# A change to a kernel

A Trainium2 kernel in Tile for eight cores. Each change is traced through the code before it is run; then its result is given, and at the end why.

## The inputs

From the reference program:

~~~python
D_MODEL = 1024
BATCH = 1
SEQ = 256
DEPTH = 2
N_A = DEPTH // 2
N_B = DEPTH - N_A
FOX_HEADS = 16
FOX_HEAD_DIM = D_MODEL // FOX_HEADS
DIFF_HEADS = 8
DIFF_HEAD_DIM = D_MODEL // (2 * DIFF_HEADS)
DIFF_V_DIM = 2 * DIFF_HEAD_DIM
N_EXPERTS = 16
N_GROUPS = 4
EXPERTS_PER_GROUP = N_EXPERTS // N_GROUPS
TOP_K = 2
D_EXPERT = 512
Q_BLOCK = 128
DEEPNORM_ALPHA = (2 * DEPTH) ** 0.25
DEEPNORM_BETA = (8 * DEPTH) ** -0.25
LN_EPS = 1e-5
NEG_INF = -1e30
kernel_name = "yoco_fox_diffattn_grouped_moe_deepnorm_adaln"
~~~

The reference program's inputs, by name, type and shape, before any split over the cores:

~~~text
x: bfloat16 [1, 256, 1024]
c: bfloat16 [1, 1024]
ada_w: bfloat16 [2, 1024, 6144]
ada_b: bfloat16 [2, 6144]
ln_attn_g: bfloat16 [2, 1024]
ln_attn_b: bfloat16 [2, 1024]
ln_ffn_g: bfloat16 [2, 1024]
ln_ffn_b: bfloat16 [2, 1024]
fox_w_in: bfloat16 [1, 1024, 3088]
fox_b_f: bfloat16 [1, 16]
fox_w_o: bfloat16 [1, 1024, 1024]
kv_ada_w: bfloat16 [1024, 2048]
kv_ada_b: bfloat16 [2048]
kv_w: bfloat16 [1024, 2048]
diff_w_q: bfloat16 [1, 1024, 1024]
diff_lambda: bfloat16 [1, 4, 64]
diff_norm_g: bfloat16 [1, 128]
diff_w_o: bfloat16 [1, 1024, 1024]
router_w: bfloat16 [1024, 16]
router_b: bfloat16 [16]
moe_w_gate: bfloat16 [2, 16, 1024, 512]
moe_w_up: bfloat16 [2, 16, 1024, 512]
moe_w_down: bfloat16 [2, 16, 512, 1024]
~~~

## The kernel

This version passes the check below. Lines that stand in the diff are not repeated here, as marked.

~~~python
import math
import ml_dtypes
import numpy as np
import concourse.bass as bass
# ... lines 5 to 10 stand in the diff
GROUPS = [list(range(8))]
EIGHT = ("core_a", "core_b", "hbm")
ALPHA = (2 * 2) ** 0.25
EPS = 1e-5
LAM_INIT = 0.8 - 0.6 * math.exp(-0.3 * 1)
def input_shard_spec():
    return {
        "c": (None, EIGHT),
        "ada_w": (None, EIGHT, None),
        "kv_ada_w": (EIGHT, None),
        "fox_w_o": (None, EIGHT, None),
        "diff_w_q": (None, None, EIGHT),
        "diff_w_o": (None, EIGHT, None),
        "moe_w_gate": (None, EIGHT, None, None),
        "moe_w_up": (None, EIGHT, None, None),
        "moe_w_down": (None, EIGHT, None, None),
    }
def _consts():
    i = np.arange(128)
    ident = np.eye(128, dtype=np.float32)
    tri = (i[:, None] <= i[None, :]).astype(np.float32)
    neg = np.where(i[None, :] <= i[:, None], 0.0, -1e30).astype(np.float32)
    sel = np.zeros((2, 128, 224), np.float32)
    for t2 in range(2):
        for p in range(128):
            sel[t2, p, 96 + t2 * 16 + p % 16] = 1.0
    ones = np.ones((128, 128), np.float32)
    cb = np.concatenate([ident, tri, ones, neg, sel[0], sel[1]], axis=1)
    blk = (i[:, None] % 32 == i[None, :] % 32).astype(np.float32) / 1024.0
    cf = np.concatenate([blk, ident], axis=1).astype(np.float32)
    slopes = 2.0 ** (-8.0 * np.arange(1, 9) / 8)
    kb = (slopes[:, None] * np.arange(256)[None, :]).astype(np.float32)
    return cb.astype(ml_dtypes.bfloat16), cf, kb.astype(ml_dtypes.bfloat16)
def kernel(tc, ins, outs):
    nc = tc.nc
    out = outs[0]
    cb_np, cf_np, kb_np = _consts()
    cb_d = nc.inline_tensor(cb_np, name="cst_b")
# ... lines 49 to 55 stand in the diff
        tc.sbuf_pool(name="b4", bufs=6) as B4,
        tc.psum_pool(name="ps", bufs=4) as PS,
        tc.psum_pool(name="pa", bufs=4) as PA,
    ):
        def sb(name, shape, dt=F32, tag=None):
            return P.tile(shape, dt, name=name, tag=tag or name)
        def b4(name, shape, dt=BF):
            return B4.tile(shape, dt, name=name, tag="b4")
        def wk(tag, shape, dt=F32):
            return W.tile(shape, dt, name=tag, tag=tag)
        def ps(shape, dt=F32):
            return PS.tile(shape, dt, name="ps", tag="ps")
# ... lines 68 to 153 stand in the diff
        ones = cb[:, 256:384]
        neg = cb[:, 384:512]
        selw = [cb[:, 512:736], cb[:, 736:960]]
        blk = cf[:, 0:128]
# ... lines 158 to 170 stand in the diff
        nc.tensor.transpose(prmT_ps[:, 0:112], prm[0:112, :], ident[0:112, 0:112])
        adab = sb("adab", [128, 112])
        V.tensor_copy(adab[:], prmT_ps[:, 0:112])
        prmT2 = ps([128, 256], BF)
        nc.tensor.transpose(prmT2[:, 0:128], prm2[:], ident)
        lnc = sb("lnc", [128, 65])
        V.tensor_copy(lnc[:], prmT2[:, 0:65])
        modc = sb("modc", [128, 112])
        def ada(pieces, base, name):
            n = sum(p.shape[1] // 128 for p in pieces)
            pt = ps([128, n, 2])
            j = 0
            for piece in pieces:
                for q in range(piece.shape[1] // 128):
# ... lines 185 to 191 stand in the diff
                inc = cc.remote_dma_broadcast_einops(ev[:], mine[:], remote_sem=r, repeat="R p f -> S p R f")
                cc.wait_inc(r, inc, acquire=[ev[:]])
# ... lines 194 to 205 stand in the diff
            xp = pa([128, 4, 256], BF)
            for kk in range(4):
                k = half * 4 + kk
                for t in range(2):
                    nc.tensor.transpose(xp[:, kk, t * 128:t * 128 + 128], xs[:, t, k * 128:k * 128 + 128], ident)
            for kk in range(4):
                k = half * 4 + kk
                if k % 2 == 0:
# ... lines 214 to 224 stand in the diff
            for k in range(8):
                mm(pv[:], lhsT=hT[:, k, t * 128:t * 128 + 128], rhs=wv[:, k, :], start=(k == 0), stop=(k == 7))
            V.tensor_add(fz[:, t, :], pv[:, 128:130], bfx[:])
            for h in range(2):
                S.copy(vz[:, t, h, 64 * h:64 * h + 64], pv[:, 64 * h:64 * h + 64])
        pq = ps([128, 256])
        for k in range(8):
            mm(pq[:], lhsT=wq[:, k, :], rhs=hT[:, k, :], start=(k == 0), stop=(k == 7))
        S.mul(qT[:], pq[:], 0.125)
        pk = ps([128, 256])
        for k in range(8):
            mm(pk[:], lhsT=wk_[:, k, :], rhs=hT[:, k, :], start=(k == 0), stop=(k == 7))
        for h in range(2):
            V.tensor_copy(kz[64 * h:64 * h + 64, h, :], pk[64 * h:64 * h + 64, :])
        fa = sb("fa", [128, 2, 2])
        S.activation(fa[:], fz[:], ACT.Abs)
        S.activation(fa[:], fa[:], ACT.Exp, scale=-1.0)
# ... lines 242 to 262 stand in the diff
                pl = ps([128, 256])
                mm(pl[:, 0:n], lhsT=qT[:, t * 128:t * 128 + 128], rhs=kz[:, h, 0:n], start=True, stop=False)
                mm(pl[:, t * 128:n], lhsT=ident, rhs=neg, start=False, stop=False)
                for j in range(2):
                    if t == 0:
                        mm(pl[:, 0:128], lhsT=nlh[:, j, 0, h:h + 1].to_broadcast([128, 128]), rhs=tri, start=False, stop=(j == 1))
                    else:
                        mm(pl[:, 0:256], lhsT=nlh[:, j, 0, h:h + 1].to_broadcast([128, 128]), rhs=tri_ones, start=False, stop=False)
                        mm(pl[:, 128:256], lhsT=nlh[:, j, 1, h:h + 1].to_broadcast([128, 128]), rhs=tri, start=False, stop=(j == 1))
# ... lines 272 to 279 stand in the diff
                mm(po[:, t * 128:t * 128 + 128], lhsT=vz[:, kt, h, :], rhs=PT[:, t, h, kt, :], start=(i == 0), stop=(i == len(lst) - 1))
# ... lines 281 to 291 stand in the diff
                    ex[:, j], hl[:, j, :].rearrange("p (g c) -> p c g", c=2).unsqueeze(3).to_broadcast([128, 2, 4, 32])
                )
            pr = ps([128, 256])
            for c in range(2):
                for j in range(n):
                    mm(pr[:, c * 128:c * 128 + 128], lhsT=ex[:, j, c].rearrange("p g t -> p (g t)"), rhs=ident, start=(j == 0), stop=(j == n - 1))
            r = sb(name, [128, 256], F32, name[:2])
            S.copy(r[:], pr[:])
            return r
        GA, LG, LB, GF, FG, FB, AF, BFc, X2s, X2b = {}, {}, {}, {}, {}, {}, {}, {}, {}, {}
        def prep_layer(l):
            t1 = sb(f"t1_{l}", [128, 8])
            V.tensor_scalar_add(t1[:], mcol(l, 2), 1.0)
            GA[l] = rows_from_cols(f"GA{l}", t1[:])
            t2 = sb(f"t2_{l}", [128, 8])
            V.tensor_scalar_add(t2[:], mcol(l, 5), 1.0)
            GF[l] = rows_from_cols(f"GF{l}", t2[:])
            t3 = sb(f"t3_{l}", [128, 8])
            V.tensor_scalar_mul(t3[:], lncol(0, l), ALPHA)
            LG[l] = rows_from_cols(f"LG{l}", t3[:])
            t4 = sb(f"t4_{l}", [128, 8])
            V.tensor_scalar_mul(t4[:], lncol(1, l), ALPHA)
            LB[l] = rows_from_cols(f"LB{l}", t4[:])
            if l == 0:
                t5 = sb(f"t5_{l}", [128, 8])
                V.tensor_scalar_mul(t5[:], lncol(2, l), ALPHA)
                FG[l] = rows_from_cols(f"FG{l}", t5[:])
                t6 = sb(f"t6_{l}", [128, 8])
                V.tensor_scalar_mul(t6[:], lncol(3, l), ALPHA)
                FB[l] = rows_from_cols(f"FB{l}", t6[:])
            else:
                FG[l] = rows_from_cols(f"FG{l}", lncol(2, l), exact=True)
                FB[l] = rows_from_cols(f"FB{l}", lncol(3, l), exact=True)
            s1 = sb(f"s1_{l}", [128, 8])
            V.tensor_scalar_add(s1[:], mcol(l, 4), 1.0)
            af = sb(f"af_{l}", [128, 8])
            V.tensor_mul(af[:], lncol(0, l), s1[:])
            bf_ = sb(f"bf_{l}", [128, 8])
            V.tensor_mul(bf_[:], lncol(1, l), s1[:])
            V.tensor_add(bf_[:], bf_[:], mcol(l, 3))
# ... lines 332 to 338 stand in the diff
                cc.wait_inc(r, inc, acquire=[rv[:]])
            py = ps([128, 256])
# ... lines 341 to 349 stand in the diff
            st = wk("st", [128, 2])
            V.scalar_tensor_tensor(z[:], z[:], 1.0, xa[:], op0=ALU.mult, op1=ALU.add, accum_out=st[:, 0:1])
            zj = wk("zj", [128, 256])
            S.activation(zj[:], z[:], ACT.Square, accum_out=st[:, 1:2])
            pst = ps([128, 2])
            mm(pst[:], lhsT=blk, rhs=st[:], start=True, stop=True)
            mn = wk("mn", [128, 2])
            V.tensor_copy(mn[:], pst[:])
            m2 = wk("m2", [128, 1])
            V.tensor_scalar(m2[:], mn[:, 0:1], mn[:, 0:1], -EPS, ALU.mult, ALU.add)
            V.scalar_tensor_tensor(m2[:], m2[:], -1.0, mn[:, 1:2], op0=ALU.mult, op1=ALU.add)
            nc.gpsimd.tensor_tensor(m2[:], m2[:], mhalf[:], op=ALU.pow)
            xn = sb(name + "_xn", [128, 256], F32, name[:2] + "xn")
            V.tensor_scalar(xn[:], z[:], mn[:, 0:1], m2[:], ALU.subtract, ALU.mult)
            return xn
        def transposed_affine(xn, a, b, name, dt):
            pt = ps([128, 2, 4, 32])
            for c in range(2):
                nc.tensor.transpose(pt[:, c].rearrange("p g t -> p (g t)"), xn[:, c * 128:c * 128 + 128], identf)
            av = a.rearrange("p (g c) -> p c g", c=2).unsqueeze(3).to_broadcast([128, 2, 4, 32])
            bv = b.rearrange("p (g c) -> p c g", c=2).unsqueeze(3).to_broadcast([128, 2, 4, 32])
            t = wk("taf", [128, 2, 4, 32])
            V.tensor_tensor(t[:], pt[:], av, op=ALU.mult)
            r = sb(name, [128, 2, 4, 32], dt, name[:2])
# ... lines 374 to 380 stand in the diff
                    ev[:].rearrange("p r c g t -> p r (c g t)"), src[:].rearrange("p c g t -> p (c g t)"),
                    remote_sem=r, repeat="R p f -> S p R f")
# ... lines 383 to 389 stand in the diff
            for src in (hh, hl):
                for k in range(8):
                    mm(pl[:], lhsT=src[:, k % 2, k // 2, :], rhs=rw[:, k, :], start=(i == 0), stop=(i == 15))
                    i += 1
            nm = wk("rnm", [32, 1])
            V.tensor_reduce(nm[:], pl[:], axis=AX.X, op=ALU.max, negate=True)
            ex = wk("rex", [32, 16])
            ssum = wk("rss", [32, 1])
            S.activation(ex[:], pl[:], ACT.Exp, bias=nm[:], accum_out=ssum[:])
            V.reciprocal(ssum[:], ssum[:])
            sel = wk("rsel", [32, 4, 2, 2])
            sel16 = sel[:].rearrange("p a b c -> p (a b c)")
            V.scalar_tensor_tensor(sel16, ex[:], ssum[:], rb[:], op0=ALU.mult, op1=ALU.add)
            M = wk("rM", [32, 4, 2])
            N = wk("rN", [32, 4, 2])
            V.tensor_tensor(M[:], sel[:, :, :, 0], sel[:, :, :, 1], op=ALU.max)
            V.tensor_tensor(N[:], sel[:, :, :, 0], sel[:, :, :, 1], op=ALU.min)
            t1 = wk("rt1", [32, 4])
            t2 = wk("rt2", [32, 4])
            n1 = wk("rn1", [32, 4])
            V.tensor_tensor(t1[:], M[:, :, 0], M[:, :, 1], op=ALU.max)
            V.tensor_tensor(t2[:], M[:, :, 0], M[:, :, 1], op=ALU.min)
            V.tensor_tensor(n1[:], N[:, :, 0], N[:, :, 1], op=ALU.max)
            V.tensor_tensor(t2[:], t2[:], n1[:], op=ALU.max)
            V.tensor_tensor(t1[:], t1[:], t2[:], op=ALU.add)
            gm = wk("rgm", [32, 1])
            V.tensor_reduce(gm[:], t1[:], axis=AX.X, op=ALU.max)
            V.tensor_scalar(t1[:], t1[:], gm[:], None, ALU.is_ge)
            mk = wk("rmk", [32, 4, 4])
            selg = sel[:].rearrange("p a b c -> p a (b c)")
            V.tensor_tensor(mk[:], selg, t2[:].unsqueeze(2).to_broadcast([32, 4, 4]), op=ALU.is_ge)
            V.tensor_tensor(mk[:], mk[:], t1[:].unsqueeze(2).to_broadcast([32, 4, 4]), op=ALU.mult)
            w = wk("rw_", [32, 16])
            ws = wk("rws", [32, 1])
            V.scalar_tensor_tensor(w[:], ex[:], 1.0, mk[:].rearrange("p a b -> p (a b)"), op0=ALU.mult, op1=ALU.mult, accum_out=ws[:])
            V.reciprocal(ws[:], ws[:])
            gt = sb(f"gt{l}", [32, 8, 2])
            V.tensor_scalar_mul(gt[:].rearrange("p s e -> p (s e)"), w[:], ws[:])
            gm_ = sb(f"gm{l}", [32, 8, 2])
            with tc.collective(replica_groups=GROUPS, shared_outs=[gm_[:]], sems=1, stream=f"gt{l}") as cc:
# ... lines 430 to 437 stand in the diff
            idb = ident[0:32, 0:32].unsqueeze(1).to_broadcast([32, 16, 32])
            for j in range(2):
                nc.gpsimd.tensor_tensor(
                    gd[:, j].rearrange("p e r t -> p (e r) t"),
                    gh[:, j].rearrange("p e r -> p (e r)").unsqueeze(2).to_broadcast([32, 16, 32]), idb, op=ALU.mult)
            pg = ps([128, 512])
            for j in range(2):
                mm(pg[:], lhsT=ones[0:32, :], rhs=gd[:, j].rearrange("p e r t -> p (e r t)"), start=(j == 0), stop=(j == 1))
            grow = sb(f"grow{l}", [128, 2, 256], F32, "grow")
            for e in range(2):
                S.copy(grow[:, e].rearrange("p (t r q) -> p r t q", t=2, r=8), pg[:, e * 256:e * 256 + 256].rearrange("p (r t q) -> p r t q", t=2, r=8))
            return grow
        def tokv(a, k):
# ... lines 451 to 466 stand in the diff
                    nc.gpsimd.tensor_tensor(s2[:], s[:], grow[:, e, :], op=ALU.mult)
                    V.tensor_tensor(aT[:, m, :], s2[:], pgu[:, 1, :], op=ALU.mult)
                for t in range(2):
                    for h in range(2):
                        for m in range(4):
                            mm(acc[t][h][:], lhsT=aT[:, m, t * 128:t * 128 + 128], rhs=d_[:, m, h * 512:h * 512 + 512],
                               start=(e == 0 and m == 0), stop=(e == 1 and m == 3))
            for t in range(2):
                for h in range(2):
                    if h == 0:
                        S.copy(part[:, t, h * 512:h * 512 + 512], acc[t][h][:])
                    else:
# ... lines 479 to 485 stand in the diff
                    mm(pp[:], lhsT=oT[l][:, t * 128:t * 128 + 128], rhs=wo[l][:, h * 512:h * 512 + 512], start=True, stop=True)
                    dst = part[:, t, h * 512:h * 512 + 512]
                    if rowscale is None:
                        if h == 0:
                            S.copy(dst, pp[:])
                        else:
                            V.tensor_copy(dst, pp[:])
                    else:
                        if h == 0:
                            S.mul(dst, pp[:], rowscale[t][:])
# ... lines 496 to 506 stand in the diff
            x1 = sb(f"x1a{l}", [128, 256], F32, "x1a")
# ... lines 508 to 525 stand in the diff
        bqk = sb("bqk", [128, 3])
        for i, w_ in enumerate((dq, dk, dv)):
            pb = ps([128, 2])
            for k in range(8):
# ... lines 530 to 540 stand in the diff
        V.tensor_reduce(le[:], lp[:], axis=AX.X, op=ALU.add)
        S.activation(le[:], le[:], ACT.Exp)
        nlam = sb("nlam", [128, 1])
        V.tensor_sub(nlam[:], le[:, 1:2], le[:, 0:1])
# ... lines 545 to 562 stand in the diff
            mm(pk[:], lhsT=dks[:, k, :], rhs=tokv(x2all, k), start=(k == 0), stop=(k == 7))
        for h in range(2):
            V.tensor_scalar_add(kz1[64 * h:64 * h + 64, h, :], pk[64 * h:64 * h + 64, :], bqk[64 * h:64 * h + 64, 1:2])
# ... lines 566 to 578 stand in the diff
            n = 128 * (t + 1)
            es = []
            for h in range(2):
                pl = ps([128, 256])
                mm(pl[:, 0:n], lhsT=q1[:, t * 128:t * 128 + 128], rhs=kz1[:, h, 0:n], start=True, stop=False)
                mm(pl[:, t * 128:n], lhsT=ident, rhs=neg, start=False, stop=False)
                mm(pl[:, 0:n], lhsT=ident, rhs=kbias[:, 0:n], start=False, stop=True)
                es.append(softmax_row(pl, n, f"d{h}"))
            (p1, r1), (p2, r2) = es
            V.tensor_mul(r2[:], r2[:], nlam[:])
# ... lines 589 to 596 stand in the diff
                mm(pod[:], lhsT=PT1[:, t, kt, :], rhs=v1[:, kt, :], start=(kt == 0), stop=(kt == t))
            for kt in range(t + 1):
                mm(po[:, t * 128:t * 128 + 128], lhsT=v1[:, kt, :], rhs=PT1[:, t, kt, :], start=(kt == 0), stop=(kt == t))
            sq = wk("sq", [128, 128])
            ms = sb(f"ms{t}", [128, 1])
            S.activation(sq[:], pod[:], ACT.Square, accum_out=ms[:])
            V.tensor_scalar(ms[:], ms[:], 1.0 / 128, EPS, ALU.mult, ALU.add)
            nc.gpsimd.tensor_tensor(ms[:], ms[:], mhalf[:], op=ALU.pow)
            rsc.append(ms)
            V.tensor_scalar_mul(oT[1][:, t * 128:t * 128 + 128], po[:, t * 128:t * 128 + 128], gn[:])
        xn2 = ffn_half(1, {"part": oproj(1, rsc), "xa": xa2})
        fo = sb("fo", [128, 256])
        V.tensor_mul(fo[:], xn2[:], FG[1][:])
        fob = sb("fob", [128, 256], BF)
        V.tensor_add(fob[:], fo[:], FB[1][:])
        fall = b4("fall", [128, 8, 256])
        with tc.collective(replica_groups=GROUPS, shared_outs=[fall[:]], sems=1, stream="fin") as cc:
            (r,) = cc.sems
            inc = cc.remote_dma_broadcast_einops(fall[:], fob[:], remote_sem=r, repeat="R p f -> S p R f")
            cc.wait_inc(r, inc, acquire=[fall[:]])
        ov = out[0].rearrange("(t r p) (g f) -> g t p r f", t=2, r=8, g=4)
        for g in range(4):
            for t in range(2):
                eng = nc.sync if t == 0 else nc.scalar
                eng.dma_start(out=ov[g, t], in_=fall[32 * g + 16 * t:32 * g + 16 * t + 16])
~~~

## The check

Each version is built for the chip and then run in the instruction-level simulator with its race detector on. The run must end, and the outputs must be finite and agree with the reference within bounds. A version can fail by a data race, a semaphore race, a deadlock, NaN or inf, wrong values, a read of memory that it has not written, or a refusal by the build. The simulator fills memory that was never written with NaN and refuses most reads of bytes that still belong to an earlier tile. Tile gives a tile its slot at its first write; tiles of one tag take their slots in the order in which the code first writes them, while other ready work may be reordered; a deadlock over slots is found when the kernel is built.

## Change 1, to the kernel above

~~~diff
--- before.py
+++ after.py
@@ -5,6 +5,7 @@
 from concourse import mybir
 BF = mybir.dt.bfloat16
 F32 = mybir.dt.float32
+HF = mybir.dt.float16
 ALU = mybir.AluOpType
 ACT = mybir.ActivationFunctionType
 AX = mybir.AxisListType
@@ -49,7 +50,6 @@
     cf_d = nc.inline_tensor(cf_np, name="cst_f")
     kb_d = nc.inline_tensor(kb_np, name="cst_k")
     pid = nc.sync.partition_id()
-    ld = nc.sync.dma_start
     with (
         tc.sbuf_pool(name="sb", bufs=1) as P,
         tc.sbuf_pool(name="wk", bufs=2) as W,
@@ -68,86 +68,107 @@
         def pa(shape, dt=F32):
             return PA.tile(shape, dt, name="pa", tag="pa")
         mm = nc.tensor.matmul
+        last_ld = [None]
+        gate = [None]
+        def ld(out, in_):
+            i = nc.sync.dma_start(out=out, in_=in_)
+            if gate[0] is not None:
+                tc.add_manual_dep(i.ins, gate[0].ins.name, mybir.DependencyInfo(mybir.DependencyClass.Sync, mybir.DependencyReason.DATA), reason="load after milestone")
+                gate[0] = None
+            if last_ld[0] is not None:
+                tc.add_manual_dep(i.ins, last_ld[0].ins.name, mybir.DependencyInfo(mybir.DependencyClass.NoSync, mybir.DependencyReason.DATA), reason="load order")
+            last_ld[0] = i
+            return i
         V = nc.vector
         S = nc.scalar
         cb = sb("cb", [128, 4 * 128 + 448], BF)
         cf = sb("cf", [128, 256])
         c_col = sb("c_col", [128, 1], BF)
-        with nc.allow_non_contiguous_dma(reason="128 elements"):
-            ld(out=c_col[:], in_=ins["c"][:, :].rearrange("o p -> p o"))
         ada0a = b4("ada0a", [128, 2048])
-        ld(out=ada0a[:], in_=ins["ada_w"][0, :, 0:2048])
         prm = sb("prm", [128, 128], BF)
-        ld(out=prm[0:96, :], in_=ins["ada_b"][:, :].rearrange("l (k p) -> (l k) p", p=128))
-        ld(out=prm[96:112, :], in_=ins["kv_ada_b"][:].rearrange("(k p) -> k p", p=128))
-        ld(out=cb[:], in_=cb_d[:, :])
         xs = b4("xs", [128, 2, 1024])
-        ld(out=xs[:], in_=ins["x"][0].rearrange("(t p) d -> p t d", p=128))
         prm2 = sb("prm2", [128, 128], BF)
-        V.memset(prm2[64:128, :], 0.0)
-        for i, n in enumerate(["ln_attn_g", "ln_attn_b", "ln_ffn_g", "ln_ffn_b"]):
-            ld(out=prm2[16 * i:16 * i + 16, :], in_=ins[n][:, :].rearrange("l (k p) -> (l k) p", p=128))
-        ld(out=prm2[64:65, :], in_=ins["diff_norm_g"][:, :])
         fw = ins["fox_w_in"][0].rearrange("(k p) n -> p k n", p=128)
         wv = sb("wv", [128, 8, 130], BF)
         wq = sb("wq", [128, 8, 128], BF)
         wk_ = sb("wk_", [128, 8, 128], BF)
         bfx = sb("bfx", [128, 2], BF)
-        with nc.allow_non_contiguous_dma(reason="two columns"):
-            ld(out=wv[:, :, 128:130], in_=fw[:, :, bass.ds(pid * 2 + 3072, 2)])
-        ld(out=wv[:, :, 0:128], in_=fw[:, :, bass.ds(pid * 128 + 2048, 128)])
-        ld(out=wq[:], in_=fw[:, :, bass.ds(pid * 128, 128)])
-        ld(out=wk_[:], in_=fw[:, :, bass.ds(pid * 128 + 1024, 128)])
-        ld(out=bfx[:], in_=ins["fox_b_f"][0:1, bass.ds(pid * 2, 2)].to_broadcast([128, 2]))
-        ld(out=cf[:], in_=cf_d[:, :])
         ada0b = sb("ada0b", [128, 4096], BF, "w8a")
-        ld(out=ada0b[:], in_=ins["ada_w"][0, :, 2048:6144])
         wo = [sb("wo0", [128, 1024], BF), sb("wo1", [128, 1024], BF)]
-        ld(out=wo[0][:], in_=ins["fox_w_o"][0])
         xP = sb("xP", [128, 256], BF)
         xv = ins["x"][0].rearrange("(t r p) (g f) -> g r t p f", t=2, r=8, g=4)
-        for g in range(4):
-            ld(out=xP[32 * g:32 * g + 32, :], in_=xv[g, bass.ds(pid, 1)].rearrange("o t p f -> (o t) p f"))
         rw = sb("rw", [128, 8, 16], BF)
-        ld(out=rw[:], in_=ins["router_w"].rearrange("(k p) e -> p k e", p=128))
         rb = sb("rb", [32, 16], BF)
-        ld(out=rb[:], in_=ins["router_b"][:].unsqueeze(0).to_broadcast([32, 16]))
-        mg, mu, md = [], [], []
-        def load_moe(l):
+        mg, mu, md = {}, {}, {}
+        kvw = ins["kv_w"].rearrange("(k p) n -> p k n", p=128)
+        kbias = sb("kbias", [128, 256], BF)
+        lmb = sb("lmb", [128, 4, 64], BF)
+        def moe_pieces(l):
+            ps_ = []
             for e in range(2):
-                a = sb(f"mg{l}{e}", [128, 8, 512], BF, "w8a" if l and e else None)
-                b = sb(f"mu{l}{e}", [128, 8, 512], BF, "w8b" if l and e else None)
+                t = "w8a w8b w8c".split() if l and e else [None] * 3
+                a = sb(f"mg{l}{e}", [128, 8, 512], BF, t[0])
+                b = sb(f"mu{l}{e}", [128, 8, 512], BF, t[1])
+                d = sb(f"md{l}{e}", [128, 4, 1024], BF, t[2])
+                mg[l, e], mu[l, e], md[l, e] = a, b, d
                 ga = ins["moe_w_gate"][l, e].rearrange("(k p) f -> p k f", p=128)
                 ub = ins["moe_w_up"][l, e].rearrange("(k p) f -> p k f", p=128)
+                dd = ins["moe_w_down"][l, e].rearrange("(k p) f -> p k f", p=128)
+                for w, src in ((a, ga), (b, ub)):
+                    for h in range(2):
+                        ps_.append((w[:, 4 * h:4 * h + 4, :], src[:, 4 * h:4 * h + 4, :]))
                 for h in range(2):
-                    ld(out=a[:, 4 * h:4 * h + 4, :], in_=ga[:, 4 * h:4 * h + 4, :])
-                    ld(out=b[:, 4 * h:4 * h + 4, :], in_=ub[:, 4 * h:4 * h + 4, :])
-                mg.append(a)
-                mu.append(b)
-                d = sb(f"md{l}{e}", [128, 4, 1024], BF, "w8c" if l and e else None)
-                dd = ins["moe_w_down"][l, e].rearrange("(k p) f -> p k f", p=128)
-                for h in range(2):
-                    ld(out=d[:, 2 * h:2 * h + 2, :], in_=dd[:, 2 * h:2 * h + 2, :])
-                md.append(d)
-        load_moe(0)
-        ada1a = sb("ada1a", [128, 4096], BF, "w8b")
-        ld(out=ada1a[:], in_=ins["ada_w"][1, :, 0:4096])
-        ada1b = sb("ada1b", [128, 4096], BF, "w8c")
-        ld(out=ada1b[:, 0:2048], in_=ins["ada_w"][1, :, 4096:6144])
-        ld(out=ada1b[:, 2048:4096], in_=ins["kv_ada_w"][:, :])
-        dq = sb("dq", [128, 8, 128], BF, "wq")
-        dk = sb("dk", [128, 8, 128], BF, "wk_")
-        dv = sb("dv", [128, 8, 128], BF)
-        kvw = ins["kv_w"].rearrange("(k p) n -> p k n", p=128)
-        ld(out=dq[:], in_=ins["diff_w_q"][0].rearrange("(k p) n -> p k n", p=128))
-        ld(out=dk[:], in_=kvw[:, :, bass.ds(pid * 128, 128)])
-        ld(out=dv[:], in_=kvw[:, :, bass.ds(pid * 128 + 1024, 128)])
-        kbias = sb("kbias", [128, 256], BF)
-        ld(out=kbias[:], in_=kb_d[bass.ds(pid, 1), :].to_broadcast([128, 256]))
-        lmb = sb("lmb", [128, 4, 64], BF)
-        ld(out=lmb[:], in_=ins["diff_lambda"][0:1].to_broadcast([128, 4, 64]))
-        ld(out=wo[1][:], in_=ins["diff_w_o"][0])
-        load_moe(1)
+                    ps_.append((d[:, 2 * h:2 * h + 2, :], dd[:, 2 * h:2 * h + 2, :]))
+            return ps_
+        V.memset(prm2[64:128, :], 0.0)
+        with nc.allow_non_contiguous_dma(reason="128 elements"):
+            ld(out=c_col[:], in_=ins["c"][:, :].rearrange("o p -> p o"))
+        ld(out=ada0a[:], in_=ins["ada_w"][0, :, 0:2048])
+        ld(out=cb[:], in_=cb_d[:, :])
+        ld(out=xs[:], in_=ins["x"][0].rearrange("(t p) d -> p t d", p=128))
+        ld(out=prm[0:96, :], in_=ins["ada_b"][:, :].rearrange("l (k p) -> (l k) p", p=128))
+        ld(out=prm[96:112, :], in_=ins["kv_ada_b"][:].rearrange("(k p) -> k p", p=128))
+        def loads_fox():
+            with nc.allow_non_contiguous_dma(reason="two columns"):
+                ld(out=wv[:, :, 128:130], in_=fw[:, :, bass.ds(pid * 2 + 3072, 2)])
+            ld(out=wv[:, :, 0:128], in_=fw[:, :, bass.ds(pid * 128 + 2048, 128)])
+            ld(out=bfx[:], in_=ins["fox_b_f"][0:1, bass.ds(pid * 2, 2)].to_broadcast([128, 2]))
+            ld(out=wq[:], in_=fw[:, :, bass.ds(pid * 128, 128)])
+            ld(out=wk_[:], in_=fw[:, :, bass.ds(pid * 128 + 1024, 128)])
+            ld(out=ada0b[:, 0:2048], in_=ins["ada_w"][0, :, 2048:4096])
+            ld(out=ada0b[:, 2048:4096], in_=ins["ada_w"][0, :, 4096:6144])
+            ld(out=wo[0][:], in_=ins["fox_w_o"][0])
+            for i, n in enumerate(["ln_attn_g", "ln_attn_b", "ln_ffn_g", "ln_ffn_b"]):
+                ld(out=prm2[16 * i:16 * i + 16, :], in_=ins[n][:, :].rearrange("l (k p) -> (l k) p", p=128))
+            ld(out=prm2[64:65, :], in_=ins["diff_norm_g"][:, :])
+            for g in range(4):
+                ld(out=xP[32 * g:32 * g + 32, :], in_=xv[g, bass.ds(pid, 1)].rearrange("o t p f -> (o t) p f"))
+            ld(out=cf[:], in_=cf_d[:, :])
+            ld(out=rw[:], in_=ins["router_w"].rearrange("(k p) e -> p k e", p=128))
+            ld(out=rb[:], in_=ins["router_b"][:].unsqueeze(0).to_broadcast([32, 16]))
+        def loads_l1():
+            ada1a = sb("ada1a", [128, 4096], BF, "w8b")
+            ada1b = sb("ada1b", [128, 4096], BF, "w8c")
+            dq = sb("dq", [128, 8, 128], BF, "wq")
+            dk = sb("dk", [128, 8, 128], BF, "wk_")
+            dv = sb("dv", [128, 8, 128], BF)
+            ld(out=ada1a[:, 0:2048], in_=ins["ada_w"][1, :, 0:2048])
+            ld(out=ada1b[:, 2048:4096], in_=ins["kv_ada_w"][:, :])
+            ld(out=ada1a[:, 2048:4096], in_=ins["ada_w"][1, :, 2048:4096])
+            ld(out=ada1b[:, 0:2048], in_=ins["ada_w"][1, :, 4096:6144])
+            ld(out=dq[:], in_=ins["diff_w_q"][0].rearrange("(k p) n -> p k n", p=128))
+            ld(out=dk[:], in_=kvw[:, :, bass.ds(pid * 128, 128)])
+            ld(out=dv[:], in_=kvw[:, :, bass.ds(pid * 128 + 1024, 128)])
+            ld(out=kbias[:], in_=kb_d[bass.ds(pid, 1), :].to_broadcast([128, 256]))
+            ld(out=lmb[:], in_=ins["diff_lambda"][0:1].to_broadcast([128, 4, 64]))
+            ld(out=wo[1][:], in_=ins["diff_w_o"][0])
+            return ada1a, ada1b, dq, dk, dv
+        def run_pieces(p, n, after=None):
+            if after is not None:
+                gate[0] = after
+            for o, i in p[:n]:
+                ld(out=o, in_=i)
+            del p[:n]
         ident = cb[:, 0:128]
         tri = cb[:, 128:256]
         tri_ones = cb[:, 128:384]
@@ -158,13 +179,15 @@
         identf = cf[:, 128:256]
         mhalf = sb("mhalf", [128, 1])
         nc.gpsimd.memset(mhalf[:], -0.5)
+        ident16 = sb("ident16", [128, 128], HF)
+        V.tensor_copy(ident16[:], ident)
         ce = sb("ce", [128, 1])
         S.activation(ce[:], c_col[:], ACT.Exp, scale=-1.0)
         V.tensor_scalar_add(ce[:], ce[:], 1.0)
         V.reciprocal(ce[:], ce[:])
         cs = sb("cs", [128, 1])
         V.tensor_mul(cs[:], ce[:], c_col[:])
-        c2 = sb("c2", [128, 2], BF)
+        c2 = sb("c2", [128, 2], HF)
         V.tensor_copy(c2[:, 0:1], cs[:])
         V.tensor_sub(c2[:, 1:2], cs[:], c2[:, 0:1])
         prmT_ps = ps([128, 256], BF)
@@ -185,7 +208,7 @@
                     mm(pt[:, j, :], lhsT=piece[:, q * 128:q * 128 + 128], rhs=c2[:], start=True, stop=True)
                     j += 1
             mine = sb(name + "_m", [128, n])
-            V.tensor_reduce(mine[:], pt[:], axis=AX.X, op=ALU.add)
+            mi = V.tensor_reduce(mine[:], pt[:], axis=AX.X, op=ALU.add)
             ev = sb(name + "_e", [128, 8, n])
             with tc.collective(replica_groups=GROUPS, shared_outs=[ev[:]], sems=1, stream=name) as cc:
                 (r,) = cc.sems
@@ -194,12 +217,16 @@
             dst = modc[:, base:base + n]
             V.tensor_reduce(dst, ev[:].rearrange("p r j -> p j r"), axis=AX.X, op=ALU.add)
             V.tensor_add(dst, dst, adab[:, base:base + n])
-        ada([ada0a[:]], 0, "adaA")
+            return mi
+        gate[0] = ada([ada0a[:]], 0, "adaA")
+        loads_fox()
+        m0 = moe_pieces(0)
+        run_pieces(m0, 2)
         def mcol(l, s):
             return modc[:, l * 48 + s * 8:l * 48 + s * 8 + 8]
         def lncol(i, l):
             return lnc[:, i * 16 + l * 8:i * 16 + l * 8 + 8]
-        hT = b4("hT", [128, 8, 256])
+        hT = b4("hT", [128, 8, 256], HF)
         sc1 = sb("sc1", [128, 8])
         V.tensor_scalar_add(sc1[:], mcol(0, 1), 1.0)
         for half in range(2):
@@ -214,11 +241,11 @@
                     V.tensor_scalar(hT[:, k, :], xp[:, kk, :], sc1[:, k:k + 1], modc[:, k:k + 1], ALU.mult, ALU.add)
                 else:
                     S.activation(hT[:, k, :], xp[:, kk, :], ACT.Identity, bias=modc[:, k:k + 1], scale=sc1[:, k:k + 1])
-        vz = sb("vz", [128, 2, 2, 128], BF)
+        vz = sb("vz", [128, 2, 2, 128], HF)
         nc.gpsimd.memset(vz[:], 0.0)
-        kz = sb("kz", [128, 2, 256], BF)
+        kz = sb("kz", [128, 2, 256], HF)
         nc.gpsimd.memset(kz[:], 0.0)
-        qT = sb("qT", [128, 256], BF)
+        qT = sb("qT", [128, 256], HF)
         fz = sb("fz", [128, 2, 2])
         for t in range(2):
             pv = ps([128, 130])
@@ -242,21 +269,21 @@
         S.activation(fa[:], fa[:], ACT.Ln, bias=1.0)
         nlf = sb("nlf", [128, 2, 2])
         V.scalar_tensor_tensor(nlf[:], fz[:], 0.0, fa[:], op0=ALU.min, op1=ALU.subtract)
-        nlh = sb("nlh", [128, 2, 2, 2], BF)
+        nlh = sb("nlh", [128, 2, 2, 2], HF)
         V.tensor_scalar_mul(nlh[:, 0], nlf[:], -1.0)
         V.scalar_tensor_tensor(nlh[:, 1], nlf[:], -1.0, nlh[:, 0], op0=ALU.mult, op1=ALU.subtract)
         def softmax_row(pl, n, tag):
             nm = wk("nm" + tag, [128, 1])
             V.tensor_reduce(nm[:], pl[:, 0:n], axis=AX.X, op=ALU.max, negate=True)
-            pe = wk("pe" + tag, [128, 256], BF)
+            pe = wk("pe" + tag, [128, 256], HF)
             ssum = wk("ss" + tag, [128, 1])
             S.activation(pe[:, 0:n], pl[:, 0:n], ACT.Exp, bias=nm[:], accum_out=ssum[:])
             rs = wk("rs" + tag, [128, 1])
             V.reciprocal(rs[:], ssum[:])
             return pe, rs
         po = pa([128, 256])
-        oT = [sb("oT0", [128, 256], BF), sb("oT1", [128, 256], BF)]
-        PT = sb("PT", [128, 2, 2, 2, 128], BF)
+        oT = [sb("oT0", [128, 256], HF), sb("oT1", [128, 256], HF)]
+        PT = sb("PT", [128, 2, 2, 2, 128], HF)
         for t in range(2):
             n = 128 * (t + 1)
             for h in range(2):
@@ -272,8 +299,8 @@
                 pe, rs = softmax_row(pl, n, f"f{h}")
                 V.tensor_scalar_mul(pe[:, 0:n], pe[:, 0:n], rs[:])
                 for kt in range(t + 1):
-                    pt = ps([128, 128], BF)
-                    nc.tensor.transpose(pt[:], pe[:, kt * 128:kt * 128 + 128], ident)
+                    pt = ps([128, 128], HF)
+                    nc.tensor.transpose(pt[:], pe[:, kt * 128:kt * 128 + 128], ident16[:])
                     V.tensor_copy(PT[:, t, h, kt, :], pt[:])
             lst = [(h, kt) for h in range(2) for kt in range(t + 1)]
             for i, (h, kt) in enumerate(lst):
@@ -281,11 +308,11 @@
             V.tensor_copy(oT[0][:, t * 128:t * 128 + 128], po[:, t * 128:t * 128 + 128])
         ada([ada0b[:]], 16, "adaB")
         def rows_from_cols(name, col, exact=False):
-            hl = wk("rc_hl", [128, 2, 8], BF)
+            hl = wk("rc_hl", [128, 2, 8], HF)
             V.tensor_copy(hl[:, 0, :], col)
             if not exact:
                 V.tensor_sub(hl[:, 1, :], col, hl[:, 0, :])
-            ex = wk("rc_ex", [128, 2, 2, 4, 32], BF)
+            ex = wk("rc_ex", [128, 2, 2, 4, 32], HF)
             n = 1 if exact else 2
             for j in range(n):
                 nc.gpsimd.tensor_copy(
@@ -332,7 +359,7 @@
             AF[l], BFc[l] = af, bf_
         prep_layer(0)
         def reduce_partials(src, name):
-            rv = b4(name + "_rv", [128, 2, 1024])
+            rv = b4(name + "_rv", [128, 2, 1024], HF)
             with tc.collective(replica_groups=GROUPS, shared_outs=[rv[:]], sems=1, stream=name) as cc:
                 (r,) = cc.sems
                 inc = cc.remote_dma_broadcast_einops(rv[:], src[:], remote_sem=r, rearrange="R (S p) t f -> S (R p) t f", sizes={"S": 8})
@@ -341,9 +368,9 @@
             i = 0
             for g in range(4):
                 for t in range(2):
-                    mm(py[:], lhsT=selw[t][:, 96 - 32 * g:224 - 32 * g], rhs=rv[:, t, g * 256:g * 256 + 256], start=(i == 0), stop=(i == 7))
+                    mi = mm(py[:], lhsT=selw[t][:, 96 - 32 * g:224 - 32 * g], rhs=rv[:, t, g * 256:g * 256 + 256], start=(i == 0), stop=(i == 7))
                     i += 1
-            return py
+            return py, mi
         def post_norm(py, grow, xa, name):
             z = wk("z", [128, 256])
             V.tensor_mul(z[:], py[:], grow[:])
@@ -374,7 +401,7 @@
             V.tensor_tensor(r[:], t[:], bv, op=ALU.add)
             return r
         def gather(src, name):
-            ev = b4(name + "_all", [128, 8, 2, 4, 32])
+            ev = b4(name + "_all", [128, 8, 2, 4, 32], HF)
             with tc.collective(replica_groups=GROUPS, shared_outs=[ev[:]], sems=1, stream=name) as cc:
                 (r,) = cc.sems
                 inc = cc.remote_dma_broadcast_einops(
@@ -383,7 +410,7 @@
                 cc.wait_inc(r, inc, acquire=[ev[:]])
             return ev
         def router(hf, hh, l):
-            hl = wk("hlo", [128, 2, 4, 32], BF)
+            hl = wk("hlo", [128, 2, 4, 32], HF)
             V.tensor_sub(hl[:], hf[:], hh[:])
             pl = ps([32, 16])
             i = 0
@@ -430,8 +457,8 @@
                 (r,) = cc.sems
                 inc = cc.remote_dma_broadcast_einops(gm_[:], gt[:], remote_sem=r, rearrange="R p S e -> S p R e")
                 cc.wait_inc(r, inc, acquire=[gm_[:]])
-            gd = wk("gd", [32, 2, 2, 8, 32], BF)
-            gh = wk("gh", [32, 2, 2, 8], BF)
+            gd = wk("gd", [32, 2, 2, 8, 32], HF)
+            gh = wk("gh", [32, 2, 2, 8], HF)
             gv = gm_[:].rearrange("p r e -> p e r")
             V.tensor_copy(gh[:, 0], gv)
             V.tensor_tensor(gh[:, 1], gv, gh[:, 0], op=ALU.subtract)
@@ -451,16 +478,20 @@
             return a[:, :, k % 2, k // 2, :].rearrange("p r (t q) -> p t r q", t=2)
         def moe(hall, grow, l):
             acc = [[pa([128, 512]) for _ in range(2)] for _ in range(2)]
-            part = b4(f"mp{l}", [128, 2, 1024])
+            first = None
+            part = b4(f"mp{l}", [128, 2, 1024], HF)
             for e in range(2):
-                g_, u_, d_ = mg[l * 2 + e], mu[l * 2 + e], md[l * 2 + e]
-                aT = wk("aT", [128, 4, 256], BF)
+                g_, u_, d_ = mg[l, e], mu[l, e], md[l, e]
+                aT = wk("aT", [128, 4, 256], HF)
                 for m in range(4):
                     pgu = ps([128, 2, 256])
                     for j, w_ in enumerate((g_, u_)):
                         for k in range(8):
-                            mm(pgu[:, j, :], lhsT=w_[:, k, m * 128:m * 128 + 128],
+                            mi = mm(pgu[:, j, :], lhsT=w_[:, k, m * 128:m * 128 + 128],
                                rhs=tokv(hall, k), start=(k == 0), stop=(k == 7))
+                            if first is None:
+                                first = mi
+                                hooks["hg"](mi)
                     s = wk("sil", [128, 256])
                     S.activation(s[:], pgu[:, 0, :], ACT.Silu)
                     s2 = wk("sil2", [128, 256])
@@ -479,7 +510,7 @@
                         V.tensor_copy(part[:, t, h * 512:h * 512 + 512], acc[t][h][:])
             return part
         def oproj(l, rowscale=None):
-            part = b4(f"op{l}", [128, 2, 1024])
+            part = b4(f"op{l}", [128, 2, 1024], HF)
             for t in range(2):
                 for h in range(2):
                     pp = pa([128, 512])
@@ -496,11 +527,17 @@
                         else:
                             V.tensor_scalar_mul(dst, pp[:], rowscale[t][:])
             return part
+        hooks = {}
+        def after_opr(mi):
+            hooks["opr"](mi)
+        def after_mpr(mi):
+            hooks["mpr"](mi)
         def ffn_half(l, xa):
-            py = reduce_partials(xa["part"], f"opr{l}")
+            py, mi = reduce_partials(xa["part"], f"opr{l}")
+            after_opr(mi)
             xn = post_norm(py, GA[l], xa["xa"], f"an{l}")
             hf = transposed_affine(xn, AF[l][:], BFc[l][:], f"hf{l}", F32)
-            hh = sb(f"hh{l}", [128, 2, 4, 32], BF)
+            hh = sb(f"hh{l}", [128, 2, 4, 32], HF)
             S.copy(hh[:], hf[:])
             hall = gather(hh, f"hg{l}")
             grow = router(hf, hh, l)
@@ -508,18 +545,31 @@
             V.tensor_mul(x1[:], xn[:], LG[l][:])
             V.tensor_add(x1[:], x1[:], LB[l][:])
             part = moe(hall, grow, l)
-            pm = reduce_partials(part, f"mpr{l}")
+            pm, mi = reduce_partials(part, f"mpr{l}")
+            after_mpr(mi)
             return post_norm(pm, GF[l], x1, f"fn{l}")
         xa0 = sb("xa0", [128, 256])
         V.tensor_scalar_mul(xa0[:], xP[:], ALPHA)
+        l1 = []
+        def hg0_hook(mi):
+            run_pieces(m0, 12, mi)
+            l1.extend(loads_l1())
+        hooks["opr"] = lambda mi: run_pieces(m0, 2, mi)
+        hooks["hg"] = hg0_hook
+        m1 = []
+        def mpr0_hook(mi):
+            m1.extend(moe_pieces(1))
+            run_pieces(m1, 2, mi)
+        hooks["mpr"] = mpr0_hook
         xn1 = ffn_half(0, {"part": oproj(0), "xa": xa0})
+        ada1a, ada1b, dq, dk, dv = l1
         ada([ada1a[:], ada1b[:]], 48, "adaC")
         prep_layer(1)
         s_q = sb("s_q", [128, 8])
         V.tensor_scalar_add(s_q[:], mcol(1, 1), 1.0)
         s_kv = sb("s_kv", [128, 8])
         V.tensor_scalar_add(s_kv[:], modc[:, 104:112], 1.0)
-        sh2 = sb("sh2", [128, 2, 2, 8], BF)
+        sh2 = sb("sh2", [128, 2, 2, 8], HF)
         for i, col in enumerate((mcol(1, 0), modc[:, 96:104])):
             V.tensor_copy(sh2[:, i, 0, :], col)
             V.tensor_tensor(sh2[:, i, 1, :], col, sh2[:, i, 0, :], op=ALU.subtract)
@@ -530,11 +580,13 @@
                 mm(pb[:], lhsT=w_[:, k, :], rhs=sh2[:, min(i, 1), :, k], start=(k == 0), stop=(k == 7))
             V.tensor_reduce(bqk[:, i:i + 1], pb[:], axis=AX.X, op=ALU.add)
         V.tensor_scalar_mul(bqk[:, 0:1], bqk[:, 0:1], 0.125)
-        dqs, dks, dvs = dq, dk, dv
+        dqs = sb("dqs", [128, 8, 128], HF)
+        dks = sb("dks", [128, 8, 128], HF)
+        dvs = sb("dvs", [128, 8, 128], HF)
         for k in range(8):
-            nc.gpsimd.tensor_scalar_mul(dqs[:, k, :], dq[:, k, :], s_q[:, k:k + 1])
-            nc.gpsimd.tensor_scalar_mul(dks[:, k, :], dk[:, k, :], s_kv[:, k:k + 1])
-            nc.gpsimd.tensor_scalar_mul(dvs[:, k, :], dv[:, k, :], s_kv[:, k:k + 1])
+            V.tensor_scalar_mul(dqs[:, k, :], dq[:, k, :], s_q[:, k:k + 1])
+            S.mul(dks[:, k, :], dk[:, k, :], s_kv[:, k:k + 1])
+            (S.mul if k % 2 else V.tensor_scalar_mul)(dvs[:, k, :], dv[:, k, :], s_kv[:, k:k + 1])
         lp = sb("lp", [128, 2, 64])
         V.tensor_tensor(lp[:], lmb[:, 0:4:2, :], lmb[:, 1:4:2, :], op=ALU.mult)
         le = sb("le", [128, 2])
@@ -545,18 +597,23 @@
         V.tensor_scalar_add(nlam[:], nlam[:], -LAM_INIT)
         gn = sb("gn", [128, 1])
         V.tensor_scalar_mul(gn[:], lnc[:, 64:65], 1.0 - LAM_INIT)
-        x2T = transposed_affine(xn1, lncol(2, 0), lncol(3, 0), "x2T", BF)
+        x2T = transposed_affine(xn1, lncol(2, 0), lncol(3, 0), "x2T", HF)
         x2all = gather(x2T, "x2g")
         xa2 = sb("xa2", [128, 256])
         V.tensor_mul(xa2[:], xn1[:], FG[0][:])
         V.tensor_add(xa2[:], xa2[:], FB[0][:])
-        q1 = sb("q1", [128, 256], BF)
-        kz1 = sb("kz1", [128, 2, 256], BF)
+        hooks["opr"] = lambda mi: run_pieces(m1, 2, mi)
+        hooks["hg"] = lambda mi: run_pieces(m1, 12, mi)
+        hooks["mpr"] = lambda mi: None
+        q1 = sb("q1", [128, 256], HF)
+        kz1 = sb("kz1", [128, 2, 256], HF)
         nc.gpsimd.memset(kz1[:], 0.0)
-        v1 = sb("v1", [128, 2, 128], BF)
+        v1 = sb("v1", [128, 2, 128], HF)
         pq = ps([128, 256])
         for k in range(8):
-            mm(pq[:], lhsT=dqs[:, k, :], rhs=tokv(x2all, k), start=(k == 0), stop=(k == 7))
+            mi = mm(pq[:], lhsT=dqs[:, k, :], rhs=tokv(x2all, k), start=(k == 0), stop=(k == 7))
+            if k == 0:
+                run_pieces(m1, 4, mi)
         S.activation(q1[:], pq[:], ACT.Identity, bias=bqk[:, 0:1], scale=0.125)
         pk = ps([128, 256])
         for k in range(8):
@@ -566,13 +623,13 @@
         pvt = ps([128, 256])
         for k in range(8):
             mm(pvt[:], lhsT=dvs[:, k, :], rhs=tokv(x2all, k), start=(k == 0), stop=(k == 7))
-        vT = sb("vT", [128, 256], BF)
+        vT = sb("vT", [128, 256], HF)
         S.activation(vT[:], pvt[:], ACT.Identity, bias=bqk[:, 2:3])
         for t in range(2):
-            pt = ps([128, 128], BF)
-            nc.tensor.transpose(pt[:], vT[:, t * 128:t * 128 + 128], ident)
+            pt = ps([128, 128], HF)
+            nc.tensor.transpose(pt[:], vT[:, t * 128:t * 128 + 128], ident16[:])
             V.tensor_copy(v1[:, t, :], pt[:])
-        PT1 = sb("PT1", [128, 2, 2, 128], BF)
+        PT1 = sb("PT1", [128, 2, 2, 128], HF)
         po = pa([128, 256])
         rsc = []
         for t in range(2):
@@ -589,8 +646,8 @@
             V.tensor_scalar_mul(p1[:, 0:n], p1[:, 0:n], r1[:])
             V.scalar_tensor_tensor(p1[:, 0:n], p2[:, 0:n], r2[:], p1[:, 0:n], op0=ALU.mult, op1=ALU.add)
             for kt in range(t + 1):
-                pt = ps([128, 128], BF)
-                nc.tensor.transpose(pt[:], p1[:, kt * 128:kt * 128 + 128], ident)
+                pt = ps([128, 128], HF)
+                nc.tensor.transpose(pt[:], p1[:, kt * 128:kt * 128 + 128], ident16[:])
                 V.tensor_copy(PT1[:, t, kt, :], pt[:])
             pod = ps([128, 128])
             for kt in range(t + 1):
~~~

### Trace

1. The diff in order:
 - `HF` (float16) added. The plain `ld` alias becomes a function that chains each load to the previous one with NoSync and can take one Sync `gate`.
 - Load block: six loads stay at the top. The rest move into `loads_fox()`, `loads_l1()` and `moe_pieces(l)`/`run_pieces`. Tags `w8a`/`w8b`/`w8c`, `wq` and `wk_` are kept; `mg`/`mu`/`md` become dictionaries.
 - `ident16` is new and `c2` becomes HF.
 - `ada` returns its reduce. `gate[0] = ada([ada0a[:]], 0, "adaA")`, then `loads_fox()`, then two pieces of `m0`.
 - `hT`, `vz`, `kz`, `qT`, `nlh`, `pe`, `oT`, `PT`, `ex`, `rv`, gathered tiles, `gd`, `aT`, `part`, `sh2` and layer 1 tiles become HF.
 - `reduce_partials` returns `py, mi`; hooks are added.
 - `dqs`, `dks`, `dvs` become own tiles, scaled by V and S instead of GpSimd.
 - Transposes of HF data use `ident16`.

2. Load gates. Can SP wait for an instruction that needs a later load? The first gate is the reduce in adaA. It needs `c2` (from `c_col`) and `ada0a`, both loaded ungated. The opr0 gate is the last matmul of `reduce_partials`; it needs `cb` and the fox loads, which stand earlier in the chain. The hg0 gate is the first MoE matmul, `w_[:, k, m * 128:m * 128 + 128]` with e=0, m=0, j=0, k=0. It reads `mg00`, pieces 0 and 1, loaded by `run_pieces(m0, 2)`. No gate waits on a load behind it.

3. MoE counts. There are 12 pieces per layer. Layer 0: 2 after adaA (`mg00`), 2 at opr0 (`mu00`), and `del p[:n]` leaves 8 for `run_pieces(m0, 12, mi)`. That hook runs right after the first matmul is created, so `md00` and the e=1 weights are written in the code before their first reads. In layer 1, 2 load at mpr0 (`mg10`), 4 at `k == 0` of `pq` (`mu10`, `md10`), 2 at opr1 (`mg11`), 4 at hg1 (`mu11`, `md11`). All 12 are covered before use.

4. Shared slots. `mg11` follows `ada0b` in `w8a`; `ada0b` is last read in adaB, before layer 1. `mu11` and `md11` follow `ada1a` and `ada1b`, last read in adaC, before the hg1 hook. `dq` and `dk` follow `wq` and `wk_`, whose matmuls precede the hg0 hook. No load of one of these tiles comes before the earlier tile's last reader in the code, so no slot cycle appears.

5. Names and reads after the move: who writes each tile before its first read?
 - `cb`, `xs`, `prm`, `c_col` and `ada0a` are written by loads at the top, and `ident16` copies `ident` out of `cb` afterwards.
 - `wv`, `bfx`, `wq`, `wk_`, `ada0b`, `wo[0]`, `xP`, `cf`, `rw` and `rb` are written in `loads_fox()`; their readers stand after that call.
 - `prm2` is written at the top only by `V.memset(prm2[64:128, :], 0.0)`. Rows 0 to 63 come from `ld(out=prm2[16 * i:16 * i + 16, :], ...)` for i = 0, 1, 2, 3 (rows 0-15 up to 48-63), and row 64 from `diff_norm_g`. All five are now inside `loads_fox()`.
 - The reader is `nc.tensor.transpose(prmT2[:, 0:128], prm2[:], ident)`. It is an unchanged line between the hunk ending at `prmT_ps` and `def ada`.

6. Where does that transpose stand relative to the call? The body runs in the order: `prmT_ps`, the transpose into `adab`, `prmT2 = ps(...)`, the transpose of `prm2`, `V.tensor_copy(lnc[:], prmT2[:, 0:65])`, `modc`, `def ada`, the adaA call, and then `loads_fox()`. The `def loads_fox()` higher up issues nothing by itself. So the transpose is recorded with only rows 64-127 of `prm2` written, and the five loads are recorded after it.
 Could Tile still place the loads first? Dependencies follow the order of the code: the loads write what the transpose reads, so they are a write after a read and must wait for it. The adaA gate on the first load of the group delays them as well. No schedule gives the transpose the loaded rows.

7. What is read: partitions 0-63, 128 bf16 columns each, never written. Has the slot another tile's bytes? `prm2` has its own tag and gets its slot at the memset, so these are fresh bytes, filled with NaN. `prmT2` column j holds row j of `prm2`, so `lnc` columns 0-63 take all four LayerNorm vectors from unwritten rows, and column 64 takes 0 instead of `diff_norm_g`. These feed `LG`, `LB`, `AF`, `FG`, `FB` and the final affine, so NaN would spread to the output. The read itself comes first.

8. Space, in bytes per partition. P: constants, fox weights and small loads 14688; `w8*` and nine MoE tiles 98304; `wo*` 4096; `dv` 2048; the new `dqs`/`dks`/`dvs` 6144; all other P tiles about 30816; together about 156096. B4: 6 × 4096 = 24576. W: about 14464 × 2 = 28928. The total is about 209600 against about 208 KiB, so it fits narrowly.

9. New operands.
 - HF transposes write HF PSUM tiles `pt` of 128 columns with unit step. The Trainium skill's PSUM page says transposes write the input dtype uncast and land in place where runs are even and aligned.
 - Matmuls mixing bf16 and fp16 write fp32; the Trainium skill does not say that this pairing is barred.
 - Magnitudes stored in HF (softmax rows, normalised activations, partial sums) are far below 65504. The -1e30 mask stays in bf16 `neg`.
 - `S.mul` with a [128,1] scale works on SBUF.

10. Weighing: queues, slots, counts and space close. The one fault is certain on every schedule: the transpose of `prm2` precedes the code that writes rows 0-63. The forecast is a read of never-written memory, met very early, with NaN in the outputs as its consequence if the simulator lets the read go on.

Verdict before the run: it reads memory that it has not written, or goes out of bounds (chance of passing: 3 in 100).

### Result

The version produced NaN or inf.

~~~text
concourse.bass_interp.WorkerFailure: Worker process crashed during simulation: 1 (exit code 1), 2 (exit code 1), 3 (exit code 1), 4 (exit code 1), 5 (exit code 1), 6 (exit code 1), 7 (exit code 1), 8 (exit code 1)
Worker 1 raised bass_rust.NonfiniteError: ps_154 has 8192 nan elements, 98.46153846153847%
(The other workers' errors are in this exception's `raised`, and on stderr.)
~~~

## Trying a fix

Steps 5 to 7 found it. The message's 8192 is 128 partitions × 64 unloaded rows of `prm2`; 98.46% is 64 of the 65 columns in `prmT2[:, 0:65]`. The reader must be recorded after the five `prm2` loads; moving it behind `loads_fox()` keeps the change's gated load order.

~~~diff
--- before.py
+++ after.py
@@ -195,8 +195,4 @@
         adab = sb("adab", [128, 112])
         V.tensor_copy(adab[:], prmT_ps[:, 0:112])
-        prmT2 = ps([128, 256], BF)
-        nc.tensor.transpose(prmT2[:, 0:128], prm2[:], ident)
-        lnc = sb("lnc", [128, 65])
-        V.tensor_copy(lnc[:], prmT2[:, 0:65])
         modc = sb("modc", [128, 112])
         def ada(pieces, base, name):
@@ -221,4 +217,8 @@
         gate[0] = ada([ada0a[:]], 0, "adaA")
         loads_fox()
+        prmT2 = ps([128, 256], BF)
+        nc.tensor.transpose(prmT2[:, 0:128], prm2[:], ident)
+        lnc = sb("lnc", [128, 65])
+        V.tensor_copy(lnc[:], prmT2[:, 0:65])
         m0 = moe_pieces(0)
         run_pieces(m0, 2)
~~~

The transpose now follows the memset and all five loads, so rows 0 to 64 hold data, and the first printed call that needs `lnc` is `prep_layer(0)`. The adaA gate does not need `lnc`, so no cycle arises. Tiles and space stay the same; the `ps` order shifts by one tile. The remaining risk is a fault later in the run, such as the new gates or float16 values, that the early NaN hid. Chance of passing: 88 in 100.

The patched version passed the check.

The run confirms that recording the transpose after `loads_fox()` cures the fault, and no second fault showed; it was not run on a chip. No load leaves the gated chain. The patch gives up the early `lnc`: its transpose now follows gated loads. Issuing the five `prm2` loads in the top block would be another place to mend, at the cost of taking them out from behind the gate.

## Why change 1 failed

The rule that decides is the order of the code: a load recorded after a read of the same bytes is a later write and waits for that read. The NaN fill of the check makes the missing rows visible. Before the change the five loads stood in the load block, above the transpose.

On a chip the failing order does harm too (not run): `lnc` would take whatever bytes rows 0-63 held, and 0 for `diff_norm_g`.

The trace in hindsight. The trace's cause was right, but the predicted kind of failure was not: the run reported NaN, not a refused read. Steps 5 and 6 decided it.

Step 10 puts first the wrong kind of failure: "The forecast is a read of never-written memory" — the simulator let that read go on, as the step had allowed for, and the run ended in a `NonfiniteError` on a PSUM tile, before any output. Step 7 is false where it says "The read itself comes first": it had itself noted that the slot is fresh and "filled with NaN", which is what surfaced. The rest of step 7 on `lnc` agrees with the count in the message.

Step 8 gives some subtotals, such as "14688", without their items; those that name their tiles, such as 98304 (twelve slots of 8192), recount. The patched version has the same tiles and passed, so it settles space, as it does for this check the gates, slots and operand doubts of steps 2, 4 and 9.

To carry over. When loads are moved into a function that is called later, compare the place of the call, not of the `def`, with every unchanged reader of the tiles they fill. If only part of such a tile is written before an `nc.tensor.transpose` reads it, by a memset for example, and its slot held no earlier tile, expect the rest to come out as NaN in the simulator, as here.
